# A change to a kernel

A Trainium2 kernel in raw Bass. Each change is traced through the code before it is run; then its result is given, and at the end why.

## The inputs

From the reference program:

~~~python
D_MODEL = 1024
BATCH = 1
SEQ = 256
DEPTH = 1
CHUNK = 64
RET_HEADS = 4
RET_HEAD_DIM = D_MODEL // 8
RET_WIDTH = RET_HEADS * RET_HEAD_DIM
POOL_WINDOWS = (2, 4, 8, 16)
POOL_GROUPS = len(POOL_WINDOWS)
POOL_GROUP_DIM = D_MODEL // 8
POOL_WIDTH = POOL_GROUPS * POOL_GROUP_DIM
MIX_WIDTH = RET_WIDTH + POOL_WIDTH
IN_WIDTH = 4 * RET_WIDTH + POOL_WIDTH
D_FF = ((8 * D_MODEL // 3 + 127) // 128) * 128
CONV_WIDTH = 3
ROPE_BASE = 10000.0
LN_EPS = 1e-5
RMS_EPS = 1e-6
DEEPNORM_ALPHA = (2.0 * DEPTH) ** 0.25
DEEPNORM_BETA = (8.0 * DEPTH) ** -0.25
Q_BLOCK = 128
HG_HEADS = 8
HG_DK = 128
HG_DV = D_MODEL // HG_HEADS
HG_KW = HG_HEADS * HG_DK
HG_VW = HG_HEADS * HG_DV
FOX_HEADS = 8
FOX_DH = 128
FOX_W = FOX_HEADS * FOX_DH
MEM_LEN = 256
MEM_HEADS = 4
MEM_DH = D_MODEL // MEM_HEADS
D_FF_2 = 2816
N_BRANCH = 2
EPS = 1e-6
IN_SPLITS = [HG_KW, HG_KW, HG_VW, HG_VW, FOX_W, FOX_W, FOX_W, FOX_HEADS, N_BRANCH * D_MODEL]
IN_COLS = sum(IN_SPLITS)
def setup_inputs(seed=0):
    out = dict(first_inputs(seed))
    for name, value in second_inputs(seed + 1).items():
        if name != "x":
            out[name + "_2"] = value
    return out
def setup_inputs(seed=0):
    import zlib
    import numpy as np
    out = dict(_drawn_inputs(seed))
    spreads = {}
    factors = {'conv_b': 8.0, 'b_gate_2': 8.0, 'ffn2_pre_g_2': 3.106, 'ffn2_post_g_2': 4.236}
    for name, (base, spread) in spreads.items():
        noise = np.random.default_rng([zlib.crc32(name.encode()), seed]).standard_normal(out[name].shape)
        drawn = base * np.exp(spread * noise) if base else spread * noise
        out[name] = __import__('jax').numpy.asarray(drawn.astype(out[name].dtype))
    for name, factor in factors.items():
        out[name] = (out[name] * factor).astype(out[name].dtype)
    return out
~~~

## The kernel

This version passes the check below. Parts that the changes do not touch are left out, as marked.

~~~python
from contextlib import ExitStack
import numpy as np
import concourse.bass as bass
from concourse import mybir
ALU = mybir.AluOpType
ACT = mybir.ActivationFunctionType
F32 = mybir.dt.float32
F32R = mybir.dt.float32r
BF16 = mybir.dt.bfloat16
U8 = mybir.dt.uint8
AX_X = mybir.AxisListType.X
P = 128
# ... lines 13 to 54 left out
BLOCKS = (("win1", 5), ("wout1", 2), ("up1", FB), ("down1", 0), ("upA", FB), ("downA", 0),
          ("win2", 18), ("brA", 2), ("brB", 2), ("mk", 2), ("wout2", 2), ("mva", 1), ("mq", 2), ("mvb", 1), ("mo", 2),
# ... lines 57 to 145 left out
UNIT = unit_starts()
# ... lines 147 to 150 left out
def build(nc, dram, out_dram):
    ctx = ExitStack()
    with ctx:
# ... lines 154 to 193 left out
        for name, shape, after in (("convw", [P, FC * 3], 0), ("convb", [P, FC], 288), ("pscale", [P, 4], 384),
                                   ("lbl", [P, 2, HH], 416), ("flb", [P, HH], 480)):
# ... lines 196 to 356 left out
        hid_blocked, hid_high, hid_rest = sem("hid_blocked"), sem("hid_high"), sem("hid_rest")
        hid_stored = [sem(f"hid_stored{n}") for n in range(2)]
        hid_landed = [sem(f"hid_landed{n}") for n in range(2)]
        roots_ready = sem("roots_ready")
        tile_done = sem("tile_done")
        x_ready = sem("x_ready")
        normed = sem("normed")
        rope_landed = sem("rope_landed")
        CONSTS1, CONSTS2 = 8, 4
        ROOT_ORDER = (("ret", 0),) + tuple((name, tt) for names in (
            ("ln1",), ("ln2",), ("ffn1_pre",), ("ffn1_post",), ("mix_pre",), ("hg",), ("mem_kv",), ("mix_post",), ("mem_pre",),
            ("mem_post",), ("ffn2_pre",), ("ffn2_post",)) for tt in range(TT) for name in names)
        root_count = {key: n + 1 for n, key in enumerate(ROOT_ORDER)}
        x_count = {name: 2 * TT * (n + 1) for n, name in
                   enumerate(("ln1", "ln2", "ffn1_post", "mix_post", "mem_post", "ffn2_post"))}
        normed_count = {name: 2 * TT * (n + 1) for n, name in
                        enumerate(("mix_pre", "mem_pre"))}
        def x_at(name, tt, q=1):
            return x_count[name] - 2 * TT + 2 * tt + q + 1
        def normed_at(name, tt, q=1):
            return normed_count[name] - 2 * TT + 2 * tt + q + 1
        def gain_free(name):
            if name.startswith("ln"):
                return x_ready, x_count[name[:3]]
            if name in normed_count:
                return normed, normed_count[name]
            if name in x_count:
                return x_ready, x_count[name]
            if name == "hg_norm":
                return sem("oa_ready"), TT
            if name == "mem_kv":
                return sem("mem_normed"), TT
            j = 15 if name == "gate0" else 17
            return pair_taken[j % 2], PAIR["win2", j][1] + 1
        def taken(name, j):
            n, used = PAIR[name, j]
            return n, used + 1
        def filled(name, j):
            if name in HALVES:
                return UNIT[name] + 4
            if name == "win1" and j < 2:
                return UNIT[name] + 3 + j
            if dict(BLOCKS)[name]:
                return UNIT[name] + 2 * j + 2
            return UNIT[name] + FB
        def gain_of(u):
            for n, name in enumerate(("upA", "upB")):
                if UNIT[name] <= u < UNIT[name] + 2 * FB:
                    half = (u - UNIT[name]) % 2
                    return small["wgain"][:, n, 4 * half:4 * half + 4]
            return None
        def hid_count(name, j):
            return FB * (name[-1] == "B") + j
        PRODUCT_OF = {"ffn1_post": "downA", "mem_post": "mo", "ffn2_post": "downB"}
        TILE_SIGNALS = (("wout1", 2), ("down1", 3), ("downA", 3), ("wout2", 1), ("mo", 2), ("downB", 3))
        def product_at(name, tt, n):
            before = sum(k for other, k in TILE_SIGNALS[:[o for o, _ in TILE_SIGNALS].index(name)])
            if name == "wout2":
                return (tile_done, before + 1) if tt == 0 else (unit_used, filled(name, 1))
            if tt == 0:
                return tile_done, before + n + 1
            if n == 1:
                return unit_used, filled(name, 1)
            return (tile_done, before + 3) if name.startswith("down") else (unit_used, filled(name, 1) - 1)
        def piece(name, c0, c1):
            return dram[name][P * c0:P * c1].rearrange("(p n) -> p n", p=P)
        block = ctx.enter_context(nc.Block())
        @block.sync
        def _(sync):
            def load_xt(n):
                k0, k1 = XT_PARTS[n]
                sync.dma_start(xt_raw[:, k0:k1, :], piece("x_t", k0 * S, k1 * S).rearrange("p (k t) -> p k t", t=S))\
                    .then_inc(xt_landed[n], 16)
            def load_lead():
                for n, (j, k0, k1) in enumerate(LEAD_PIECES):
                    u = 2 * (k0 // 4) + j
                    c = slice((k0 % 4) * NB, ((k1 - 1) % 4 + 1) * NB)
                    for part, (x0, _) in enumerate(XT_PARTS):
                        if part and j == 0 and x0 == k0:
                            load_xt(part)
# ... lines 437 to 442 stand in the diff
                if u >= SLOTS:
                    sync.wait_ge(unit_used, u - SLOTS + 1)
                if u in (SLOTS, SLOTS + 1):
                    sync.wait_ge(unit_landed[u - 2], 32)
                for n in range(2):
                    c = slice(2 * n * NB, 2 * (n + 1) * NB)
                    sync.dma_start(raw[:, slot, c], piece("units", u * 4 * NB + c.start, u * 4 * NB + c.stop)).then_inc(unit_landed[slot], 16)
                turn_conv(u)
# ... lines 451 to 457 stand in the diff
                    return
                n = turned_number(j)
                if odd == 0:
                    sync.wait_ge(fox_blocked, n + 1)
                    sync.dma_start(fox_turned[n], turned_home(n)).then_inc(fox_stored, 16)
                else:
                    sync.wait_ge(fox_stored, 16 * (n + 1))
                    src = fox_turned[n].rearrange("(q i) (r e) -> r i q e", q=4, r=4)
                    dst = stage[:, n % 2, :, :].rearrange("p t c -> p (t c)") if n in (4, 5) else turned_home(n)
                    for r in range(4):
                        sync.dma_start(dst[32 * r:32 * r + 32, :].rearrange("p (q e) -> p q e", q=4), src[r])\
                            .then_inc(fox_landed[n % 4], 16)
            def turn_conv(u):
                j, odd = divmod(u - UNIT["up1"] - 7, 2)
                if not 0 <= j < FB:
                    return
                if odd == 0:
                    sync.wait_ge(gv_blocked_done, j + 1)
                    sync.dma_start(gv_turned[j], gv_blocked[:, :]).then_inc(gv_stored, 16)
                else:
                    sync.wait_ge(gv_stored, 16 * (j + 1))
                    if j >= 2:
                        sync.wait_ge(sem("conv_done"), j - 1)
                    src = gv_turned[j].rearrange("(q i) (r e) -> r i q e", q=4, r=4)
                    for r in range(4):
                        sync.dma_start(gv_t[32 * r:32 * r + 32, j % 2, :, :], src[r]).then_inc(gv_landed[j % 2], 16)
            def turn(u, at, sems, n, home, landing=None, turns=1, ready=None, stored_at=None):
                blocked, stored, landed, scratch = sems
                if u == at:
                    sync.wait_ge(*(ready or (blocked, n + 1)))
                    sync.dma_start(scratch[n], home).then_inc(stored[n], 16)
                if u == at + 1:
                    sync.wait_ge(stored[n], stored_at or 16 * turns)
                    src = scratch[n].rearrange("(q i) (r e) -> r i q e", q=4, r=4)
# ... lines 492 to 505 stand in the diff
            def keys_blocked(j):
                n, count = taken("mk", j)
                return pair_taken[n], count
            def turn_tokens(u):
                for tt in range(TT):
                    turn(u, UNIT["brA"] + 9, mem_turn, tt, mem_blocked[:, tt, :])
                for j in range(2):
                    turn(u, UNIT["brB"] + 7 + 2 * j, y2_turn, j, y2_blocked[j][:, :], stored_at=16 * (j + 1))
                for j in range(2):
                    turn(u, UNIT["mk"] + 7 + 2 * j, mem_turn, j, mk_blocked[:, j, :], turns=2, ready=keys_blocked(j))
            def turn_hidden(u):
                for name in ("upA", "upB"):
                    j, odd = divmod(u - UNIT[name] - 8, 2)
                    if not 0 <= j < FB:
                        continue
                    n = hid_count(name, j)
                    if odd == 0:
                        sync.wait_ge(hid_blocked, n + 1)
                        sync.dma_start(turned[n], blocked[:, n % 2, :]).then_inc(hid_stored[n % 2], 16)
                    else:
                        sync.wait_ge(hid_stored[n % 2], 16 * (n // 2 + 1))
                        if n >= 2:
                            sync.wait_ge(hid_rest, n - 1)
                        src = turned[n].rearrange("(q i) (r e) -> r i q e", q=4, r=4)
                        for r in range(4):
                            sync.dma_start(hid_t[32 * r:32 * r + 32, n % 2, :, :], src[r]).then_inc(hid_landed[n % 2], 16)
            load_lead()
            for u in range(LEAD_UNITS, UNIT["end"]):
                load(u)
                if u == UNIT["wout1"] - 1:
                    sync.dma_start(x[:, :, :], dram["x"].rearrange("(t p) c -> p t c", p=P)).then_inc(x_landed, 16)
            for tt in range(TT):
                for q in range(2):
                    c = slice(q * NB, (q + 1) * NB) if (tt, q) != (1, 1) else slice(D - NB // 2, D)
                    if (tt, q) == (1, 1):
                        sync.wait_ge(sem("quarter_ready"), 2)
                    else:
                        sync.wait_ge(x_ready, x_at("ffn2_post", tt, q))
                    sync.dma_start(out_dram[tt * P:(tt + 1) * P, c], x[:, tt, c]).then_inc(out_stored, 16)
            sync.wait_ge(out_stored, 16 * (2 * TT + 1))
        @block.gpsimd
        def _(pool):
            pool.wait_ge(lead_landed[7], 16)
            for t, src in ((ropec, "c_ropec"), (ropes, "c_ropes")):
                pool.dma_start(t[:], dram[src]).then_inc(rope_landed, 16)
            pool.wait_ge(unit_landed[LEAD_UNITS], 32)
            for t, src in ((window, "c_window"), (decay, "c_decay"), (small["pscale"], "pool_scale")):
                pool.dma_start(t[:], dram[src]).then_inc(consts1_landed, 16)
            pool.dma_start(wpool[:, :, :], dram["w_pool"].rearrange("g c d -> c g d")).then_inc(consts1_landed, 16)
            pool.wait_ge(sem("rope_done"), 1)
            for name, src in (("wgain", "ffn_pre"), ("convw", "conv_w"), ("convb", "conv_b"), ("causal", "c_causal")):
                pool.dma_start(small[name][:], dram[src]).then_inc(consts1_landed, 16)
            pool.wait_ge(sem("rope_done"), 2)
            pool.dma_start(small["lbl"][:, :, :], dram["hg_lb_logits_2"]).then_inc(consts2_landed, 16)
            pool.dma_start(small["flb"][:, :], dram["fox_f_bias_2"].partition_broadcast(P)).then_inc(consts2_landed, 16)
            pool.dma_start(wf_raw[:, :, :], dram["w_flog"].rearrange("p (k n) -> p k n", k=KC)).then_inc(consts2_landed, 16)
            pool.dma_start(identb[:, :], dram["c_identb"]).then_inc(consts2_landed, 16)
            def clear_scores(hf):
                pool.memset(ha[:, :, :, :], 0.0).then_inc(sem("scores_clear"), 1)
            def cross_diff(hf):
                cr, b = small["crossref"][:, HALF * hf:HALF * hf + HALF], hb[:, hf, 1, :, :]
                e = he_cross[hf]
                last = lambda ap: ap.unsqueeze(2).to_broadcast([P, HALF, CHUNK])
                pool.tensor_tensor(cr, b[:, :, CHUNK], b[:, :, 0], ALU.add).then_inc(sem("cross_sum"), 1)
                pool.tensor_tensor(e[:, 1, :, 0:CHUNK], b[:, :, 0:CHUNK], last(b[:, :, 0]), ALU.subtract)
                pool.tensor_tensor(e[:, 0, :, CHUNK:P], hb[:, hf, 0, :, CHUNK:P], last(hb[:, hf, 0, :, CHUNK - 1]), ALU.add)
                pool.wait_ge(sem("cross_sum"), hf + 1)
                pool.tensor_tensor(e[:, 1, :, CHUNK:P], b[:, :, CHUNK:P], last(cr), ALU.subtract).then_inc(sem("cross_diff"), 1)
            def diff(n):
                hf, lv = HG_STEPS[n]
                e, b = level_home(n)[:, :, :, :], hb[:, hf, :, :, :]
                blocks = HALF * P // (2 * lv)
                if lv == 64:
                    ref = grid(b, lv - 1, (HALF * P + 1, TT), (2 * lv, blocks), (0, lv))
                    ins = pool.tensor_tensor(key_tokens(e, HALF * P, lv), key_tokens(b, HALF * P, lv), ref, ALU.subtract)
                else:
                    every = lambda ap: grid(ap, 0, (HALF * P, TT), (2 * lv, blocks), (1, 2 * lv))
                    ref = grid(b, lv - 1, (HALF * P + 1, TT), (2 * lv, blocks), (0, 2 * lv))
                    ins = pool.tensor_tensor(every(e), every(b), ref, ALU.subtract)
                ins.then_inc(sem("level_diff"), 1)
# ... lines 586 to 626 left out
        def _(pe):
# ... lines 628 to 945 left out
            for u in range(36):
                j, half = divmod(u, 2)
                if u == 0:
                    first_units("win2", "m2", from_y, m2_ready)
# ... lines 950 to 952 left out
                if u >= LEAD:
                    half_block("win2", j, half, between=(lambda: levels(last_levels[0])) if last_levels else None)
# ... lines 955 to 1078 left out
        def _(act):
# ... lines 1080 to 1087 left out
            def split_to(n):
                while split[0] < min(n, UNIT["end"]):
                    u = split[0]
                    act.wait_ge(unit_landed[u % SLOTS], 32 * (u // SLOTS + (u % SLOTS >= LEAD_UNITS)))
                    if u >= SLOTS:
                        act.wait_ge(unit_used, u - SLOTS + 1)
                    c = slice(0, 4 * NB)
                    g = gain_of(u)
                    if g is None:
                        act.activation(high[:, u % SLOTS, c], raw[:, u % SLOTS, c], ACT.Copy).then_inc(unit_high, 1)
                    else:
                        for k in range(4):
                            c = slice(k * NB, (k + 1) * NB)
                            ins = act.activation(high[:, u % SLOTS, c], raw[:, u % SLOTS, c], ACT.Copy, scale=g[:, k:k + 1])
                            if k < 3:
                                step(ins)
                        ins.then_inc(unit_high, 1)
                    split[0] += 1
# ... lines 1106 to 1304 left out
                        act.wait_ge(sem("scales_ready"), scales[0])
                    gate_values = block_values(u_name, j)[:, :, 0:256]
                    for tt in range(TT):
                        c = NS[pre] + tt
                        act.activation(act_[:, j % 2, tt, :], gate_values[:, tt, :], ACT.Silu, scale=recips[:, c:c + 1])\
                            .then_inc(sem("silu_done"), 1)
                    if j >= 2:
                        hidden_high(j - 2)
                for j in range(FB):
                    up_block(j)
                split_to(UNIT[d_name] + 6)
                hidden_high(FB - 2)
                split_to(UNIT[d_name] + 8)
                hidden_high(FB - 1)
                split_to(UNIT[following] + 2)
            ffn("upA", "downA", "ffn1_pre", "ln2", "win2")
            act.wait_ge(consts2_landed, 16 * CONSTS2)
            act.activation(wf_high, wf_raw[:, :, :], ACT.Copy).then_inc(sem("wf_high"), 1)
            act.wait_ge(sem("lb_shifted"), 1)
            act.activation(small["lbl"][:, :, :], small["lbl"][:, :, :], ACT.Exp).then_inc(sem("lb_exp"), 1)
            root_table()
            square_half(0, 0, "ffn1_post")
            split_to(UNIT["win2"] + LEAD)
            post_norm("ffn1_post", 0)
            group_to_high(("m2", 0), xt_high[:, 0:4, 0:P])
            square_half(1, 0, "ffn1_post")
            group_to_high(("m2", 1), xt_high[:, 4:8, 0:P])
            post_norm("ffn1_post", 1)
            tile_groups("m2", 1)
            split_to(UNIT["win2"] + 4)
            late_pre_norm("mix_pre", "ffn1_post")
            def by_heads(k, falling=False):
                tiles = stage[:, k, :, :].rearrange("p t c -> p (t c)").rearrange("p (h t d) -> p t h d", h=HALF, t=TT)
                return [tiles[:, TT - 1 - tt if falling else tt] for tt in range(TT)]
            def scaled(name, j, dst, func=ACT.Copy, factor="mix_pre", signal=None):
                values = block_values(name, j)
                for tt in range(TT):
                    c = NS[factor] + tt
                    out = dst[tt] if isinstance(dst, list) else dst[:, tt]
                    src = values[:, tt, :] if len(out.shape) == 2 else values[:, tt, :].rearrange("p (h d) -> p h d", h=HALF)
                    ins = act.activation(out, src, func, scale=recips[:, c:c + 1])
                    if tt == 0:
                        step(ins)
                ins.then_inc(signal or pair_taken[taken(name, j)[0]], 1)
            def fox_log_sigmoids():
                act.wait_ge(aux_taken[AUX["flog", 0][1]], AUX["flog", 0][2] + 1)
                step(act.activation(flabs[:, :, :], flog[:, :, :], ACT.Abs))
                settle()
                act.activation(flabs[:, :, :], flabs[:, :, :], ACT.Exp, scale=-1.0).then_inc(sem("flog_exp"), 1)
                act.wait_ge(sem("flog_exp"), 1)
                act.activation(flabs[:, :, :], flabs[:, :, :], ACT.Ln, bias=1.0).then_inc(sem("flog_ln"), 1)
            def level_exp(n):
                hf, lv = HG_STEPS[n]
                if lv in (0, 128):
                    return
                act.wait_ge(sem("level_diff"), len(LEVELS) * hf + LEVELS.index(lv) + 1)
                e = level_home(n)[:, :, :, :]
                keys, queries = key_tokens(e, HALF * P, lv), query_tokens(e, HALF * P, lv)
                act.activation(keys, keys, ACT.Exp, scale=-1.0)
                act.activation(queries, query_tokens(hb[:, hf, :, :, :], HALF * P, lv) if lv == 64 else queries, ACT.Exp)\
                    .then_inc(sem("level_exp"), 1)
            def cross_exp(hf):
                act.wait_ge(sem("cross_diff"), hf + 1)
                e = he_cross[hf]
                act.activation(e[:, 1, :, :], e[:, 1, :, :], ACT.Exp, scale=-1.0)
                act.activation(e[:, 0, :, 0:CHUNK], hb[:, hf, 0, :, 0:CHUNK], ACT.Exp)
                act.activation(e[:, 0, :, CHUNK:P], e[:, 0, :, CHUNK:P], ACT.Exp).then_inc(sem("cross_exp"), 1)
            def late_gates():
                act.wait_ge(fox_landed[2], 4 * 16)
                act.wait_ge(fox_blocked, 4)
                for n in range(HALF):
                    h = HALF + n
                    step(act.activation(he_late[:, :, n, :].rearrange("p t (q i) -> p t q i", q=4), turned_heads(2)[:, :, n],
                                        ACT.Identity, scale=small["lb"][:, 1, h:h + 1], bias=small["lb"][:, 0, h:h + 1]))
                settle()
                act.activation(hk[:, 1, :, :, :], he_late[:, :, :, :], ACT.Copy, scale=-1.0, bias=1.0).then_inc(sem("f_ready"), 1)
            def fox_queries_copy(k):
                act.wait_ge(fox_landed[k], 2 * 4 * 16)
                src = stage[:, k, :, :].rearrange("p t c -> p (t c)").rearrange("p (q m t) -> p m q t", q=4, m=8)
                act.activation(fox_home(k).rearrange("p (m q t) -> p m q t", q=4, m=8), src, ACT.Copy, scale=P ** -0.5)\
# ... lines 1385 to 1391 stand in the diff
                if u == 0:
                    scales[0] += 1
                    act.wait_ge(sem("scales_ready"), scales[0])
                if u == 3:
                    src = aux(("flogz", 0))[0:2 * HH, 0:S]
                    act.activation(flogz[:, :], src, ACT.Copy).then_inc(aux_taken[AUX["flogz", 0][1]], 1)
                if u == 4:
                    fox_log_sigmoids()
                if u == 8:
                    act.wait_ge(sem("fcum_ready"), 1)
                    for c0, w in ((0, P), (P, S)):
                        act.activation(fbias[0:FROWS, c0:c0 + w], fcum[:, 0:w], ACT.Copy).then_inc(sem("fcum_high"), 1)
                if u == 5:
                    act.wait_ge(sem("f_ready"), 1)
                    act.activation(he[:, :, :, :], he[:, :, :, :], ACT.Ln).then_inc(sem("f_log"), 1)
                if half:
                    if what in ("f", "q"):
                        if j >= 2:
                            act.wait_ge(fox_blocked, j - 1)
                        how = (ACT.Sigmoid,) if what == "f" else (ACT.Tanh, "mix_half", sem("q_tanh"))
                        scaled("win2", j, by_heads(j % 2, falling=True), *how)
                    elif what == "g":
                        act.wait_ge(sem("level_exp"), 2 * len(LEVELS))
                        act.wait_ge(sem("cross_exp"), 2)
                        scaled("win2", j, hg[:, :, c], ACT.Tanh, "mix_half", sem("g_tanh"))
                    elif what in ("fq", "fk"):
                        if j >= FOX_FIRST + 2:
                            fox_queries_copy(j - FOX_FIRST - 2)
                        if j < FOX_FIRST + 2:
                            act.wait_ge(fox_blocked, 3 + j - FOX_FIRST)
                        if j == FOX_FIRST + 1:
                            act.wait_ge(sem("hb_ready"), 2)
                        scaled("win2", j, by_heads(j % 2))
                    elif what == "i":
                        scaled("win2", j, hi_[:, :, c])
                    elif what == "fv":
                        act.wait_ge(fox_blocked, 8)
                        scaled("win2", j, fv[:, :, c])
                    else:
                        g = j - 14
                        act.wait_ge(pair_taken[j % 2], taken("win2", j)[1])
                        d = gate[g // 2][:, :, c]
                        act.activation(d, d, ACT.Tanh, scale=0.5).then_inc(sem("gate_tanh"), 1)
                if u in (7, 11):
                    k = (u - 7) // 4
                    act.wait_ge(fox_landed[2 * k + 1], 4 * 16)
                    for t in range(TT):
                        act.activation(hq[:, k, t, :, :].rearrange("p h (q i) -> p h q i", q=4), turned_heads(2 * k + 1)[:, t],
                                       ACT.Copy, scale=0.5).then_inc(q_copied, 1)
                for n in HG_SLOT[u]:
                    if n == 0:
                        level_exp(1)
                    elif n + 1 < len(HG_STEPS):
                        level_exp(n + 1)
                    if HG_STEPS[n][1] == 16:
                        cross_exp(HG_STEPS[n][0])
                if u == 10:
                    late_gates()
                if u == 12:
                    act.wait_ge(sem("f_ready"), 2)
                    act.activation(he_late[:, :, :, :], he_late[:, :, :, :], ACT.Ln).then_inc(sem("f_log"), 1)
                for n in HG_SLOT[u]:
                    if n == len(HG_STEPS) - 1:
                        def src(tt):
                            for key in (("hgo", a, b) for a in range(2) for b in range(TT)):
                                act.wait_ge(aux_taken[AUX[key][1]], AUX[key][2] + 1)
                            return ho[:, :, tt, :]
                        for tt in range(TT):
                            square_tile("hg", tt, src(tt), junk_h[:, tt, :].rearrange("p (n c) -> p n c", n=2))
                if u in OA_SLOT:
                    tt = OA_SLOT[u]
                    act.wait_ge(oa_turn[2][tt], 256)
                    src = hg[:, tt, :].rearrange("p (q k i) -> p k q i", q=4, k=KC)
                    dst = at_high[:, :, tt * P:(tt + 1) * P].rearrange("p k (q i) -> p k q i", q=4)
                    act.activation(dst, src, ACT.Copy).then_inc(sem("oa_high"), 1)
                for n in FOX_SLOT[u]:
                    if n < HH:
                        act.wait_ge(sem("fox_max"), TT * (n + 1))
                        _, bank, _ = AUX["fs", n]
                        out = aux(("fs", n))
# ... lines 1472 to 1586 left out
        def _(vec):
# ... lines 1588 to 1595 left out
            def split_to(n):
                while split[0] < min(n, UNIT["end"]):
                    u = split[0]
                    slot = u % SLOTS
                    c = slice(0, 4 * NB)
                    vec.wait_ge(unit_high, u + 1 - LEAD_UNITS)
                    g = gain_of(u)
                    if g is None:
                        vec.tensor_tensor(rest[:, slot, c], raw[:, slot, c], high[:, slot, c].bitcast(F32),
                                          ALU.subtract).then_inc(unit_rest, 1)
                    else:
                        for q in range(4):
                            c = slice(q * NB, (q + 1) * NB)
                            ins = vec.scalar_tensor_tensor(rest[:, slot, c], raw[:, slot, c], g[:, q:q + 1],
                                                           high[:, slot, c].bitcast(F32), ALU.mult, ALU.subtract)
                            if q < 3:
                                step(ins)
                        ins.then_inc(unit_rest, 1)
                    split[0] += 1
# ... lines 1615 to 1916 left out
            ffn("upA", "downA", "ffn1_pre", "win2")
# ... lines 1918 to 1937 left out
            split_to(UNIT["win2"] + LEAD)
# ... lines 1939 to 1944 left out
            split_to(UNIT["win2"] + 4)
# ... lines 1946 to 1951 left out
            def take_silu(j, d):
# ... lines 1953 to 1955 left out
                took_block("win2", j, vec.tensor_tensor(d, d, block_values("win2", j), ALU.mult))
            def take_query_silu(j):
# ... lines 1958 to 1962 left out
                values = block_values("win2", j)
# ... lines 1964 to 1968 left out
                took_block("win2", j, ins)
# ... lines 1970 to 2024 left out
                if lv:
                    blocks = HALF * P // (2 * lv)
                    mask = grid(levelmask[:, :], MASK_AT[lv], (blocks, TT), (1, blocks), (0, lv))
                    src = grid(aux(("lv", hf, lv, 0)), 0, (S, TT), (lv, blocks), (1, lv))
                    took(("lv", hf, lv, 0), vec.copy_predicated(query_tokens(ha[:, :, :, :], HALF * P, lv), mask, src))
                    vec.wait_ge(aux_taken[AUX["lv", hf, lv, 0][1]], AUX["lv", hf, lv, 0][2] + 1)
                    return
                m = levelmask[:, 0:P]
                for g in range(2):
                    src = aux(("lv", hf, 0, g)).rearrange("p (h t s) -> p h t s", h=2, t=TT)
                    for c in range(2):
                        d = ha[:, 0:TT, 2 * g + c, :]
                        ins = vec.copy_predicated(d, m.unsqueeze(1).to_broadcast([P, TT, P]), src[:, c])
                        if c == 0:
                            step(ins)
                    took(("lv", hf, 0, g), ins)
                settle()
                for g in range(2):
                    vec.wait_ge(aux_taken[AUX["lv", hf, 0, g][1]], AUX["lv", hf, 0, g][2] + 1)
            def fox_log_sigmoids():
                step(vec.memset(fones[:, :], 1.0))
                step(vec.memset(flogs[:, :, :], 0.0))
                z = aux(("flog", 0))[:, 0:2 * TT * HH].rearrange("p (t n h) -> p t n h", t=TT, n=2)
                for tt in range(TT):
                    step(vec.scalar_tensor_tensor(flog[:, tt, :], z[:, tt, 0, :], factor[tt], small["flb"][:, :], ALU.mult, ALU.add))
                settle()
                for tt in range(TT):
                    ins = vec.scalar_tensor_tensor(flog[:, tt, :], z[:, tt, 1, :], factor[tt], flog[:, tt, :], ALU.mult, ALU.add)
                    if tt == 0:
                        step(ins)
                took(("flog", 0), ins)
                vec.wait_ge(aux_taken[AUX["flog", 0][1]], AUX["flog", 0][2] + 1)
                step(vec.tensor_scalar(flmin[:, :, :], flog[:, :, :], 0.0, None, ALU.min))
                settle()
            for u in range(36):
                for n in HG_SLOT[u]:
                    hf, lv = HG_STEPS[n]
                    if lv == 0:
                        vec.wait_ge(q_copied, TT * (hf + 1))
                    elif lv == 128:
                        aux(("lv", hf, LEVELS[-1], 0))
                        apply_decays(n)
                        place_scores(n - 1)
                        place_scores(n)
                    elif n != 1:
                        apply_decays(n)
                    if n == 0:
                        apply_decays(1)
                        vec.wait_ge(sem("scores_clear"), 1)
                        place_scores(0)
                if u == 5:
                    vec.wait_ge(sem("flog_ln"), 1)
                    for c0 in (0, FROWS - HH):
                        vec.tensor_tensor(flogs[:, :, c0:c0 + HH], flabs[:, :, :], flmin[:, :, :], ALU.subtract)\
                            .then_inc(sem("flog_ready"), 1)
                if u == 7:
                    src = ps[0:FROWS, AUX["flog", 1][1], 0:S]
                    aux(("flog", 1))
                    step(vec.tensor_tensor_scan(fcum[:, 0:P], fones[:, 0:P], src[:, 0:P], 0.0, ALU.mult, ALU.subtract))
                    step(vec.tensor_tensor_scan(fcum[:, P:S], fones[:, P:S], src[:, P:S], 0.0, ALU.mult, ALU.add))
                    settle()
                    step(vec.tensor_copy(fones[:, 0:1], fcum[:, P - 1:P]))
                    settle()
                    took(("flog", 1), vec.scalar_tensor_tensor(fcum[:, 0:P], fcum[:, 0:P], fones[:, 0:1], src[:, 0:P],
                                                               ALU.subtract, ALU.add))
                    step(vec.tensor_scalar(fcum[:, P:S], fcum[:, P:S], fones[:, 0:1], None, ALU.subtract))
                    vec.wait_ge(aux_taken[AUX["flog", 1][1]], AUX["flog", 1][2] + 1)
                    step(vec.memset(fbias[:, :].bitcast(F32), 0.0))
                    settle()
                    vec.sem_inc(sem("fcum_ready"), 1)
                for n in FOX_SLOT[u]:
                    if 1 <= n < HH + 1:
                        fox_scale(n - 1)
                if u == 13:
                    vec.wait_ge(sem("f_ready"), 2)
                    step(vec.memset(scanstart_late[:, :], 1.0))
                    settle()
                    step(vec.memset(scanstart_late[:, :].rearrange("p (n t) -> p n t", t=CHUNK)[:, :, 0], 0.0))
                    settle()
                    forget_scans(1, he_late, scanstart_late)
# ... lines 2105 to 2111 stand in the diff
                        for tt in range(TT):
                            c0, c1 = (0, P) if tt == 0 else (P, P + S)
                            ins = vec.tensor_reduce(small["negmax"][:, n, tt:tt + 1], src[:, c0:c1], AX_X, ALU.max, negate=True)
                            ins.then_inc(sem("fox_max"), 1)
                j, half = divmod(u, 2)
                what = WIN2[j][0]
                c = slice((j % 2) * NB, (j % 2 + 1) * NB)
                if not half and j and WIN2[j - 1][0] in ("f", "q", "fq", "fk"):
                    n, count = taken("win2", j - 1)
                    vec.wait_ge(pair_taken[n], count)
                    src = stage[:, (j - 1) % 2, :, :].rearrange("p t c -> p (t c)")
                    if j - 1 == 3:
                        vec.wait_ge(q_copied, TT)
                    home = turned_home(turned_number(j - 1))
                    vec.transpose(home.rearrange("p (r m t) -> p r m t", r=4, m=8),
                                  src.rearrange("p (m r i) -> p r m i", m=8, r=4)).then_inc(fox_blocked, 1)
                if u == 5:
                    forget_gates()
                    forget_scans(0, he, scanstart)
                    forget_totals(0, he)
                    split_to(UNIT["win2"] + u + 5)
                for n in HG_SLOT[u]:
                    hf, lv = HG_STEPS[n]
                    if n == 0:
                        continue
                    if lv == 0:
                        vec.wait_ge(sem("scores_clear"), hf + 1)
                    if lv != 128:
                        if lv != LEVELS[-1]:
                            place_scores(n)
                    else:
                        for tt in range(TT):
                            took(("hgo", hf, tt), vec.tensor_copy(ho[:, hf, tt, :], aux(("hgo", hf, tt))))
                if half:
                    if what == "q":
                        vec.wait_ge(sem("q_tanh"), (j + 1) // 2)
                        take_query_silu(j)
                    elif what == "g":
                        vec.wait_ge(sem("g_tanh"), j % 2 + 1)
                        take_silu(j, hg[:, :, c])
                    elif what == "gate":
                        g = (j - 14) // 2
                        if g:
                            vec.wait_ge(oa_turn[2][1], 256)
                        bias, values = gain(f"gate{g}")[:, c], block_values("win2", j)
                        for tt in range(TT):
                            ins = vec.scalar_tensor_tensor(gate[g][:, tt, c], values[:, tt, :], factor[tt], bias, ALU.mult, ALU.add)
                            if tt == 0:
                                step(ins)
                        took_block("win2", j, ins)
                if u == 3:
                    fox_log_sigmoids()
                if u == 8:
                    vec.wait_ge(sem("fcum_high"), 2)
                    r = slice(FROWS - HH, FROWS)
                    for c0, w in ((0, P), (P, S)):
                        vec.tensor_tensor(fbias[r, c0:c0 + w], fcum[r, 0:w], fbias[r, c0:c0 + w].bitcast(F32), ALU.subtract)\
                            .then_inc(sem("fcum_rest"), 1)
                if u in (26, 28):
                    tt = (u - 26) // 2
                    n = NS["hg"] + tt
                    recip_roots("hg", tt)
                    step(vec.tensor_scalar(recips[:, n:n + 1], recips[:, n:n + 1], 0.5, None, ALU.mult))
                    settle()
                    g = gain("hg_norm")
                    o = ho[:, :, tt, :]
                    step(vec.scalar_tensor_tensor(o, o, recips[:, n:n + 1], halves(g), ALU.mult, ALU.mult))
                if u in (27, 29):
                    for pair in range(2):
                        vec.wait_ge(pair_taken[pair], taken("win2", 12 + pair)[1])
                    settle()
                    tt = (u - 27) // 2
                    o = ho[:, :, tt, :]
                    vec.tensor_tensor(halves(hg[:, tt, :]), o, halves(hg[:, tt, :]), ALU.mult).then_inc(sem("oa_ready"), 1)
                if u in OA_SLOT:
                    tt = OA_SLOT[u]
                    vec.wait_ge(sem("oa_high"), tt + 1)
                    src = hg[:, tt, :].rearrange("p (q k i) -> p k q i", q=4, k=KC)
                    dst, at = (ap[:, :, tt * P:(tt + 1) * P].rearrange("p k (q i) -> p k q i", q=4) for ap in (at_rest, at_high))
                    vec.tensor_tensor(dst, src, at.bitcast(F32), ALU.subtract).then_inc(sem("oa_rest"), 1)
# ... lines 2192 to 2391 left out
UNIT_WEIGHTS = {"win1": "w_in", "wout1": "w_out", "up1": "w_up", "down1": "w_down",
                "upA": "ffn1_w_in_2", "downA": "ffn1_w_down_2", "win2": "w_in_2",
# ... lines 2394 to 2396 left out
def lay_units(weights):
    out = np.empty((UNIT["end"], P, 4 * NB), np.float32)
    for name, k in BLOCKS:
# ... lines 2400 to 2405 left out
        for n in range(2 * k):
# ... lines 2407 to 2410 left out
            else:
                c0 = ({"win1": WIN1, "win2": WIN2}[name][j][1] if name.startswith("win") else
# ... lines 2413 to 2454 left out
~~~

## The check

Each version is built for the chip and then run in the instruction-level simulator with its race detector on. The run must end, and the outputs must be finite and agree with the reference within bounds. A version can fail by a data race, a semaphore race, a deadlock, NaN or inf, wrong values, a read of memory that it has not written, or a refusal by the build. The simulator fills memory that was never written with NaN and refuses most reads of bytes that still belong to an earlier tile.

## Change 1, to the kernel above

~~~diff
--- before.py
+++ after.py
@@ -437,6 +437,7 @@
                     at = u * 4 * NB
                     sync.dma_start(raw[:, u, c], piece("units", at + c.start, at + c.stop)).then_inc(lead_landed[n], 16)
             def load(u):
+                read_probabilities(u - UNIT["win2"] - 33)
                 slot = u % SLOTS
                 if u in LEAD_BEFORE:
                     sync.wait_ge(lead_landed[LEAD_BEFORE[u]], 16)
@@ -451,7 +452,7 @@
                 turn_hidden(u)
                 turn_fox(u)
                 turn_tokens(u)
-                turn_probabilities(u)
+                store_probabilities(u - UNIT["win2"] - 32)
             def turn_fox(u):
                 j, odd = divmod(u - UNIT["win2"] - 8, 2)
                 if not (0 <= j < 4 or FOX_FIRST <= j < FOX_FIRST + 4):
@@ -492,14 +493,13 @@
                     landing = home if landing is None else landing
                     for r in range(4):
                         sync.dma_start(landing[32 * r:32 * r + 32, :].rearrange("p (q e) -> p q e", q=4), src[r]).then_inc(landed[n], 16)
-            def turn_probabilities(u):
-                h = u - UNIT["win2"] - 33
+            def read_probabilities(h):
                 if 0 <= h < HH:
                     sync.wait_ge(fp_stored, 16 * (h + 1))
                     src = fp_turned[h].rearrange("(q i) (r e) -> r i q e", q=4, r=4)
                     for r in range(4):
                         sync.dma_start(fpT[32 * r:32 * r + 32, h % 3, :].rearrange("p (q e) -> p q e", q=4), src[r]).then_inc(fp_landed[h % 3], 16)
-                h += 1
+            def store_probabilities(h):
                 if 0 <= h < HH:
                     sync.wait_ge(fp_blocked, h + 1)
                     sync.dma_start(fp_turned[h], fpT[:, h % 3, :]).then_inc(fp_stored, 16)
@@ -1385,7 +1385,7 @@
                     .then_inc(fox_queries, 1)
                 act.wait_ge(fox_queries, k + 1)
             for u in range(36):
-                split_to(UNIT["win2"] + u + 5)
+                split_to(UNIT["win2"] + u + (5 if u < 26 else 4))
                 j, half = divmod(u, 2)
                 what = WIN2[j][0]
                 c = slice((j % 2) * NB, (j % 2 + 1) * NB)
@@ -2105,7 +2105,7 @@
                 if u == 14:
                     forget_totals(1, he_late)
                 if u != 5:
-                    split_to(UNIT["win2"] + u + (4 if 5 < u < 9 or 20 < u < 23 else 3 if 8 < u < 21 else 5))
+                    split_to(UNIT["win2"] + u + (5 if u < 5 else 3 if 8 < u < 21 else 4))
                 for n in FOX_SLOT[u]:
                     if n < HH:
                         src = aux(("fs", n))
~~~

### Trace

1. The diff in order.
   - `load(u)` now opens with `read_probabilities(u - UNIT["win2"] - 33)` (fp_stored, fp_turned, fpT slot h % 3, fp_landed).
   - The tail of `load(u)` calls `store_probabilities(u - UNIT["win2"] - 32)` (fp_blocked, fpT, fp_turned, fp_stored).
   - `turn_probabilities` is split into these two functions, with bodies unchanged.
   - The Scalar `split_to` reaches `u + 4` instead of `u + 5` from u = 26.
   - The Vector `split_to` expression changes. Both splits touch raw, high, rest, unit_high and unit_rest.

2. Indices, writing w for u − UNIT["win2"]. The old tail at w = 33 read h = 0 and then stored h = 1; at w = 32 it stored h = 0. The new code stores 0 at the tail of w = 32, reads 0 at the head of w = 33 and stores 1 at its tail. In the middle, w = 36 reads 3 and stores 4. At the end, w = 39 reads 6 and stores 7, and w = 40 reads 7. Every head is still handled once. Both helpers are defined in the sync function before `load` is first called with a unit past the lead, so the names resolve.

3. Can the earlier read overtake its store? It waits `fp_stored, 16 * (h + 1)`. When read h waits, stores 0..h have been issued and store h+1 has not. The full count can only come from those h+1 stores, 16 each. The Trainium skill's DMA page says only the full increment means all data landed, and warns of two DMAs in flight sharing one semaphore. Here read h always sits between store h and store h+1, so only one store is in flight.

4. Is fpT overwritten too early? Store h takes `fpT[:, h % 3, :]` after `fp_blocked >= h + 1`, and read h writes the same slot only after store h has completed. The unit loads now between read h and store h+1 touch raw, not fpT. Store h+1 uses slot (h + 1) % 3, disjoint from read h's slot. Increments of fp_landed[h % 3] keep their order and size, 4 × 16 per head. The consumers' waits are left out but count the same values.

5. Can the read at the head stall the sync queue into a cycle? Its only wait is on store h, already issued at the tail of w − 1. That tail had already waited fp_blocked h+1 before `load(w)` could begin. The head therefore adds a DMA completion and no wait on a compute engine. The later `unit_used` wait and raw DMAs follow. No new cycle arises here.

6. Scalar split. At u = 25 the bound is 30; at u = 26 it is 30 again, so no unit is split; at u = 27 it is 31; at u = 35 it is 39, formerly 40. During trip u the units up to w = u + 3 are ready before the waits of that trip, and `half_block("win2", j, half)` at u works on the unit of that half. No needed unit is missing inside the loop.

7. Vector split, old against new bound offset.
   - u = 0..4: 5 and 5; u = 5 is skipped here, and the later `u + 5` call stays.
   - u = 6..8: 4 and 4; u = 9..20: 3 and 3; u = 21, 22: 4 and 4.
   - u = 23..35: 5 and 4.

   Each split waits `unit_high, u + 1 - LEAD_UNITS`. At u = 23 Vector reaches 27 against Scalar's 28; from 26 both reach u + 4. Vector never asks for a unit Scalar has not reached in the same trip.

8. Does a later split break slot reuse? Scalar still waits `unit_landed` and `unit_used` for the slot, and Vector still follows unit_high. The sync refill waits `unit_used`, posted after PE has used the unit. Shortening the lookahead removes early demands: at u = 32 the splits need unit 35 rather than 36, and unit 35's load sits behind store 2 rather than store 3. This loosens the coupling to fp_blocked.

9. After the loop only w = 36..38 are split, where 39 was too. Could Scalar or Vector then wait for PE work needing w = 39 before splitting it? That code is left out, in lines 1472 to 1586 and 2192 to 2391. `split_to` resumes from its counter, so any later call covers unit 39. No printed line shows a wait in between.

10. Weighing: the riskiest new access is the earlier write into fpT by read h, closed by `sync.wait_ge(fp_stored, 16 * (h + 1))` with a single store in flight. The split changes only delay work with unchanged guards. The remaining doubt is a stall at the unseen hand-over into brA. The forecast is a pass.

Verdict before the run: it passes the check (chance of passing: 85 in 100).

### Result

The version passed the check. It also gave the right result on a Trainium2 chip.

## Why change 1 passed

A near version deadlocked:

~~~text
DeadlockException: Deadlock detected!
simulate(): machine quiescent with 10 timeline(s) still parked — deadlock:
  Core 0: DVE waits for ACT, ACT waits for DVE.
  Core 0: DVE is stuck at I-9094 (TensorTensor, kernel.py:1604): unit_high (Sem123) is 106 and must be >= 107. ACT I-7492 (Activation, kernel.py:1097) would add 1, but comes 5 instructions after I-7487, where ACT is stuck; 66 more instructions would add to it.
  Core 0: ACT is stuck at I-7487 (EventSemaphore, just before kernel.py:1474): fox_max (Sem241) is 0 and must be >= 2. DVE I-9096 (TensorReduce, kernel.py:2114) would add 1, but comes 1 instruction after I-9094, where DVE is stuck; 15 more instructions would add to it.
[cut]
~~~

From that version to this one:

~~~diff
--- before.py
+++ after.py
@@ -2106,5 +2106,5 @@
                     forget_totals(1, he_late)
                 if u != 5:
-                    split_to(UNIT["win2"] + u + (4 if 5 < u < 9 or 20 < u < 23 else 3 if 8 < u < 21 else 5))
+                    split_to(UNIT["win2"] + u + (5 if u < 5 else 3 if 8 < u < 21 else 4))
                 for n in FOX_SLOT[u]:
                     if n < HH:
~~~

The likeliest break was the balance between the Scalar and Vector splits. In each `for u in range(36)` trip Scalar splits first, then, where `FOX_SLOT[u]` says so, waits `fox_max`. Vector calls `split_to` first, then issues the `tensor_reduce` calls that raise `fox_max`. So in a trip u with that wait Vector may not ask for a unit that Scalar splits only in trip u + 1.

The near version shortened Scalar to `(5 if u < 26 else 4)` but kept Vector's `else 5`. At u = 26 Vector asks for win2 unit 30 while Scalar has stopped at 29; the gap of one lasts to the end of the loop.

The message shows this cycle: Vector at `unit_high` 106, needing 107; Scalar at `fox_max` 0, needing 2, with the missing `unit_high` increment 5 instructions later. The exact trip is not named; it is likely the one where n = 0 first appears in `FOX_SLOT`, at u ≥ 26.

The new `(5 if u < 5 else 3 if 8 < u < 21 else 4)` keeps Vector at or below Scalar in every trip, the separate `u + 5` call at u = 5 included. The rule comes from the code's order and the message. The kernel before the change used 5 on both sides late in the loop.

The early read is held by `sync.wait_ge(fp_stored, 16 * (h + 1))`, with one store in flight.

The trace in hindsight. Step 7 decided it: it compares both bounds per trip and finds "Vector never asks for a unit Scalar has not reached in the same trip". It does not name the `fox_max` wait that makes an excess fatal. Step 10 calls the fpT write the riskiest access, though the near version broke in the splits.

No step that the forecast rests on is false. Step 1 is loose: Scalar's `split_to` touches neither `rest` nor `unit_rest`, only Vector's does. The recounts hold: reads 0 to 7 at w = 33 to 40, Scalar bounds 30, 30, 31 and 39, Vector offsets by range, and unit 35 behind store 2 at u = 32.

Steps 4 and 9 rested on left-out lines: the `fp_landed` consumers and the code after the loop that splits the unit at w = 39, which lies past win2's 36 units. The pass settles both doubts for the simulator, and the correct chip run agrees.

To carry over. When a change shortens the lookahead of one of two engines that split the same units, compare both bounds in each trip. The consumer must not ask, before an increment its producer awaits, for a unit the producer reaches only after that wait.
